# A change to a kernel

A Trainium2 kernel in raw Bass. Each change is traced through the code before it is run; then its result is given, and at the end why.

## The inputs

From the reference program:

~~~python
D_MODEL = 1024
BATCH = 1
SEQ = 512
DEPTH = 1
DEC_BATCH = 8
DEC_SEQ = 1
PAST_LEN = 4096
PAGE_SIZE = 128
N_META = 16
POOL_WIDTH = D_MODEL // 2
POOL_WINDOWS = (2, 4, 8, 16)
N_POOL_GROUPS = len(POOL_WINDOWS)
POOL_GROUP = POOL_WIDTH // N_POOL_GROUPS
POOL_STATE = max(POOL_WINDOWS) - 1
HEAD_DIM = 64
N_HEADS = (D_MODEL // 2) // HEAD_DIM
N_KV_HEADS = 2
GQA_GROUP = N_HEADS // N_KV_HEADS
ATTN_WIDTH = N_HEADS * HEAD_DIM
KV_WIDTH = N_KV_HEADS * HEAD_DIM
MIX_WIDTH = POOL_WIDTH + ATTN_WIDTH
IN_WIDTH = POOL_WIDTH + ATTN_WIDTH + 2 * KV_WIDTH
WINDOW = 128
BLOCK = 128
ROPE_DIM = HEAD_DIM // 4
ROPE_THETA = 500000.0
D_FF = ((8 * D_MODEL // 3 + 127) // 128) * 128
EPS = 1e-6
SCALE = HEAD_DIM ** -0.5
NEG_INF = -1e30
kernel_name = 'hymba_pool_swa_sink_macaron_step'
_drawn_inputs = setup_inputs
def setup_inputs(seed: int = 0) -> dict:
    key = jax.random.key(seed)
    ks = jax.random.split(key, 24)
    nrm = lambda k, shape, scale: scale * jax.random.normal(k, shape, jnp.float32)
    gain = lambda k, shape: 1.0 + 0.05 * jax.random.normal(k, shape, jnp.float32)
    n_win = min(WINDOW, PAST_LEN)
    return {
        'x_prompt': nrm(ks[0], (BATCH, SEQ, D_MODEL), 1.0),
        'x_sample': nrm(ks[1], (DEC_BATCH, DEC_SEQ, D_MODEL), 1.0),
        'state_pool': nrm(ks[2], (DEPTH, DEC_BATCH, POOL_STATE, POOL_WIDTH), 1.0),
        'cache_k': nrm(ks[3], (DEPTH, DEC_BATCH, n_win, N_KV_HEADS, HEAD_DIM), 1.0),
        'cache_v': nrm(ks[4], (DEPTH, DEC_BATCH, n_win, N_KV_HEADS, HEAD_DIM), 1.0),
        'meta_tokens': nrm(ks[5], (N_META, D_MODEL), 1.0),
        'ffn1_norm': gain(ks[6], (DEPTH, D_MODEL)),
        'ffn1_w_gate': nrm(ks[7], (DEPTH, D_MODEL, D_FF), D_MODEL ** -0.5),
        'ffn1_w_up': nrm(ks[8], (DEPTH, D_MODEL, D_FF), D_MODEL ** -0.5),
        'ffn1_w_down': nrm(ks[9], (DEPTH, D_FF, D_MODEL), D_FF ** -0.5),
        'mix_norm': gain(ks[10], (DEPTH, D_MODEL)),
        'w_in': nrm(ks[11], (DEPTH, D_MODEL, IN_WIDTH), D_MODEL ** -0.5),
        'q_norm': gain(ks[12], (DEPTH, HEAD_DIM)),
        'k_norm': gain(ks[13], (DEPTH, HEAD_DIM)),
        'attn_sinks': nrm(ks[14], (DEPTH, N_HEADS), 1.0),
        'pool_w': nrm(ks[15], (DEPTH, N_POOL_GROUPS, POOL_GROUP, POOL_GROUP), POOL_GROUP ** -0.5),
        'pool_scale': gain(ks[16], (DEPTH, POOL_WIDTH)),
        'w_out': nrm(ks[17], (DEPTH, MIX_WIDTH, D_MODEL), MIX_WIDTH ** -0.5),
        'ffn2_norm': gain(ks[18], (DEPTH, D_MODEL)),
        'ffn2_w_gate': nrm(ks[19], (DEPTH, D_MODEL, D_FF), D_MODEL ** -0.5),
        'ffn2_w_up': nrm(ks[20], (DEPTH, D_MODEL, D_FF), D_MODEL ** -0.5),
        'ffn2_w_down': nrm(ks[21], (DEPTH, D_FF, D_MODEL), D_FF ** -0.5),
    }
def setup_inputs(seed=0):
    import zlib
    import numpy as np
    out = dict(_drawn_inputs(seed))
    spreads = {}
    factors = {'q_norm': 8.0, 'attn_sinks': 8.0, 'ffn2_norm': 3.401}
    for name, (base, spread) in spreads.items():
        noise = np.random.default_rng([zlib.crc32(name.encode()), seed]).standard_normal(out[name].shape)
        drawn = base * np.exp(spread * noise) if base else spread * noise
        out[name] = __import__('jax').numpy.asarray(drawn.astype(out[name].dtype))
    for name, factor in factors.items():
        out[name] = (out[name] * factor).astype(out[name].dtype)
    return out
~~~

## The kernel

This version passes the check below. Parts that the changes do not touch are left out, as marked.

~~~python
import math
from contextlib import ExitStack
import numpy as np
import concourse.bass as bass
from concourse import mybir
ALU = mybir.AluOpType
ACT = mybir.ActivationFunctionType
F32 = mybir.dt.float32
F32R = mybir.dt.float32r
BF16 = mybir.dt.bfloat16
AX = mybir.AxisListType.X
P = 128
D = 1024
KD = D // P
F = 2816
KF = F // P
META, SEQ, NDEC = 16, 512, 8
TP = META + SEQ
NT = TP + NDEC
NH_ALL = NT // 2
NOUT = SEQ + NDEC
NH_OUT = NOUT // 2
HD = 64
HEADS, KVH = 8, 2
GQ = HEADS // KVH
WIN = 128
POOLW = 512
NG = 4
WINDOWS = (2, 4, 8, 16)
STATE = 15
BLKS = 6
PAD = (-META) % P
NBLK = (PAD + TP) // P
QT = SEQ // P
PAST = 4096
ROPE = HD // 4
# ... lines 37 to 40 left out
N_GAIN = G_K + 1
C_SINK = N_GAIN
C_DSINK = C_SINK + HEADS
C_IDENT = C_DSINK + 1
N_FIXED = C_IDENT + P
RAW = 3
PLAIN = (4, 1)
PARTS = ((4, 7, 7), (7, 7, 7))
TILES = (8, 7, 7)
AT = (0, 8, 15)
KC = KD // 2
BLK = KC * P
IN_UNITS, OUT_UNITS = 10, KD
U_A1 = 0
U_B1 = U_A1 + 2 * PLAIN[0]
U_IN = U_B1 + 3 * KD
U_OUT = U_IN + IN_UNITS
U_A2 = U_OUT + OUT_UNITS
U_B2 = U_A2 + 2 * PLAIN[1]
U_END = U_B2 + 3 * KD
PROD = {"P1": (0, 0), "P7": (1, 5), "P6": (2, 6), "P2": (3, 2), "P5": (4, 4), "P3": (5, 3), "P4": (6, 1)}
# ... lines 62 to 70 stand in the diff
    for b in (U_B1, U_B2):
        if b <= u < b + 3 * KD:
# ... lines 73 to 76 left out
def product_no(s, p, i, name):
    n, at = PARTS[s][p], 7 * unit_no(s, p)
# ... lines 79 to 88 left out
def build(nc, a):
    ctx = ExitStack()
    at = [0]
    base = (nc.sbuf_base + 31) // 32 * 32
    ARENA = (nc.sbuf_usable_end - base) // 32 * 32 - 32
    ctx.enter_context(nc.sbuf_tensor("arena", [P, ARENA // 4], F32))
    def place(name, shape, dt=F32, offset=None):
        size = int(np.prod(shape[1:])) * (2 if dt == BF16 else 4)
        size = (size + 31) // 32 * 32
        o = at[0] if offset is None else offset
        if offset is None:
            at[0] += size
            assert at[0] <= ARENA, (name, at[0])
        return nc.alloc_sbuf_tensor_at(name, list(shape), dt, offset=base + o), o + size
    xT, _ = place("xT", [P, KD, NT])
    xhi_at = at[0]
    xhi7, _ = place("xhi7", [P, KC, 7 * NH_ALL], F32R)
    xlo_at = at[0]
    xlo7, _ = place("xlo7", [P, KC, 7 * NH_ALL], F32R)
    xfull, _ = place("xfull", [P, KC, 7 * NH_ALL], offset=xlo_at)
    xhi, xhi_end = place("xhi", [P, KD, NT], F32R, offset=xhi_at)
    xlo, xlo_end = place("xlo", [P, KD, NT], F32R, offset=xlo_at)
    h_at = at[0]
    hhi, _ = place("hhi", [P, TILES[0], NT], F32R)
    hlo, _ = place("hlo", [P, TILES[0], NT], F32R)
# ... lines 114 to 117 left out
    wlo7, _ = place("wlo7", [P, 3, 7, BLK], F32R, offset=w_at)
    whi7_at = at[0]
    whi7, _ = place("whi7", [P, 2, 7, BLK], F32R)
# ... lines 121 to 123 left out
    wlo, o = place("wlo", [P, 2, KD, P], F32R, offset=o)
    assert o <= whi7_at
    rstd, _ = place("rstd", [P, NT])
# ... lines 127 to 137 stand in the diff
    ones, _ = place("ones", [P, 1])
    headsel, _ = place("headsel", [P, 2])
    nrm, _ = place("nrm", [P, 2, 2 * BLKS])
    qnrm, _ = place("qnrm", [P, 2, GQ * QT * KVH])
    dnrm, _ = place("dnrm", [HD, 2])
    eps64, _ = place("eps64", [P, 1])
    identb, _ = place("identb", [P, P], BF16)
    maskb, _ = place("maskb", [P, 2, 2 * P], BF16)
    eps, _ = place("eps", [P, 1])
    warm, _ = place("warm", [P, 1])
    dsum, _ = place("dsum", [P, NDEC])
    small, _ = place("small", [P, 2, 32])
    nsink, _ = place("nsink", [P, HEADS + 1])
    ngain, _ = place("ngain", [P, 3 * KD])
    gains, sink, ident = fixed[:, 0:N_GAIN], fixed[:, C_SINK:C_DSINK], fixed[:, C_IDENT:N_FIXED]
# ... lines 153 to 157 left out
    mhi, o = place("mhi", [P, KD, NOUT], F32R, offset=o)
    mlo, o = place("mlo", [P, KD, NOUT], F32R, offset=o)
    assert o <= h_end
# ... lines 161 to 167 stand in the diff
    sinT, o = place("sinT", [P, NT], offset=o)
    dq, o = place("dq", [P, NDEC, KVH, GQ], offset=o)
    assert o <= h_at
    o = whi7_at
    ckT, o = place("ckT", [P, NDEC, P], offset=o)
    cv, o = place("cv", [P, NDEC, P], offset=o)
    stT, o = place("stT", [P, NG, NDEC, STATE + 1], offset=o)
    kT, o = place("kT", [P, PAD + NT], offset=o)
# ... lines 176 to 178 left out
    up, o = place("up", [P, 2, 16 + NT], offset=o)
    wsum, o = place("wsum", [P, 2, 16 + NT], offset=o)
    dprobT, o = place("dprobT", [P, HD], offset=o)
    dprob, o = place("dprob", [HD, P], offset=o)
    assert o <= w_end, (o, w_end)
# ... lines 184 to 195 stand in the diff
    ps = ctx.enter_context(nc.psum_tensor("ps", [P, 8, 512], F32))
    pair = [ps[:, 0:2, :], ps[:, 2:4, :]]
# ... lines 198 to 204 stand in the diff
        return ps[:, xbank(s, p, i), 0:n]
    def pair_bank(s, p, i, n):
        return ps[:, xbank(s, p, i) + 1, 0:n]
    def single_bank(n):
        return ps[:, 4, 0:n]
    def sem(name):
        return ctx.enter_context(nc.semaphore(name))
# ... lines 212 to 217 left out
    unit_done = sem("unit_done")
    evacuated = sem("evacuated")
# ... lines 220 to 232 left out
    nsum_filled = sem("nsum_filled")
    root_ready = sem("root_ready")
    inv_ready = sem("inv_ready")
# ... lines 236 to 240 left out
    zg_ready = sem("zg_ready")
    partner_there = [sem("partner_there0"), sem("partner_there1")]
    zsq_read = sem("zsq_read")
    cos_ready = sem("cos_ready")
    sin_ready = sem("sin_ready")
    rot_ready = sem("rot_ready")
# ... lines 247 to 250 left out
    dq_ready = sem("dq_ready")
    dscores_filled = sem("dscores_filled")
# ... lines 253 to 258 stand in the diff
    pooled = sem("pooled")
    phi_ready = sem("phi_ready")
    plo_ready = sem("plo_ready")
    step = sem("step")
    newk_placed = sem("newk_placed")
# ... lines 264 to 266 left out
    prob_ready = sem("prob_ready")
    probs_turned = sem("probs_turned")
    probT_ready = sem("probT_ready")
    attended = sem("attended")
    ohi_ready = sem("ohi_ready")
    olo_ready = sem("olo_ready")
    dnmax_ready = sem("dnmax_ready")
    dexp_ready = sem("dexp_ready")
    dprob_ready = sem("dprob_ready")
    dohi_ready = sem("dohi_ready")
    dolo_ready = sem("dolo_ready")
# ... lines 278 to 311 left out
    E_MIX = E_B1 + 3 * KD
# ... lines 313 to 317 left out
    E_USE = {u: E_MIX + i for i, u in enumerate(PAIR_USES)}
    before = {}
    for i, u in enumerate(PAIR_USES):
        prev = [v for v in PAIR_USES[:i] if pair_of[v] == pair_of[u]]
        before[u] = E_USE[prev[-1]] + 1 if prev else E_MIX - 1 + pair_of[u]
    filled = {u: i + 1 for i, u in enumerate(extra)}
# ... lines 324 to 332 left out
    def x_pair(t, d, n):
        return t[:, d // 2, (d % 2) * 2 * n:(d % 2 + 1) * 2 * n]
# ... lines 335 to 351 stand in the diff
    @block.sync
    def _(sp):
        def load(c, src, at):
# ... lines 355 to 403 left out
        for dst, src in ((cosT[:], a["cos"]), (sinT[:], a["sin"]), (ckT[:], a["ck"]), (cv[:], a["cv"]),
                         (stT[:], a["state"]), (poolw[:], a["pool_w"])):
# ... lines 406 to 410 left out
        last = slice(PAD + TP - WIN, PAD + TP)
# ... lines 412 to 423 left out
        sp.wait_ge(pooled, NG)
        sp.dma_start(a["o_pp"], ulast[:]).then_inc(mix_sent, 16)
        sp.dma_start(a["o_ps"], stT[:]).then_inc(mix_sent, 16)
        for d in range(3, KD):
            load(U_OUT + d, a["w_out"], d * KD * P)
            if d == 4:
                sp.wait_ge(mix_sent, 16 * 6)
                sp.wait_ge(unit_done, U_OUT + 2)
# ... lines 432 to 436 left out
        for p in (1, 2):
            later_units(1, p, U_B2 + p * KD - 1)
# ... lines 439 to 445 stand in the diff
                kk = at(k) if at else k
                if wait_k:
                    wait_k(k)
                for w, lo in ((whi, 0), (whi, 1), (wlo, 0)):
# ... lines 450 to 457 stand in the diff
        def x_split(n):
            return lambda k, lo, h: x_pair(xlo7 if lo else xhi7, k, n)[:, h * n:(h + 1) * n]
        def columns(hi, lo_t, c0, n):
            return lambda k, lo, h: (lo_t if lo else hi)[:, k, c0 + h * n:c0 + (h + 1) * n]
# ... lines 462 to 466 left out
        def early(c, dst, pairs, n, wait, first=False, last=False):
# ... lines 468 to 488 left out
        def norm_spread(i, c0, n, inv):
            pe.wait_ge(inv_ready, inv)
            for b, (h, o) in enumerate(blocks(c0, n)):
                last = nc.tensor.transpose(nsum[:, h, o:o + P], nrm[:, 1, b:b + 1].to_broadcast([P, P]), ident[:, :])
            last.then_inc(spread, 1)
        def plain_products_1():
# ... lines 495 to 522 left out
            for f in (2, 3):
                for j in range(2):
                    pe.wait_ge(evacuated, E_A1 + 2 * f + j - (3 if f == 2 else 1))
                    plain(2 * f + j, pair[j])
        def plain_products_2():
# ... lines 528 to 530 left out
            def plain(j, ks=None, wait_k=None):
                if ks is None or ks[0] == 0:
                    pe.wait_ge(evacuated, E_A2 + j - 1)
                product(U_A2 + j, pair[j], KD, x_split(n), n, wait_k, ks, chunk)
# ... lines 535 to 541 stand in the diff
            n = STAGES[s]["n"]
            block, slot = PROD[name]
            dst = (chain_bank(s, p, i, n) if name in ("P1", "P6", "P5", "P3") else
                   pair_bank(s, p, i, n) if name in ("P7", "P4") else single_bank(n))
            first = name in ("P1", "P7", "P2")
            for pr in range(KC):
                cols = slice(pr * P, (pr + 1) * P)
# ... lines 549 to 604 left out
        def down(s, p, d, ks=None):
# ... lines 606 to 643 left out
        def project(m, ks=None, wait_k=None):
            name = MIX[m]
            if ks is None or ks[0] == 0:
                pe.wait_ge(evacuated, before[name])
            q = name[0] == "q"
            n = NH_OUT if q else NH_ALL
            product(U_IN + m, pair[pair_of[name]], KD, columns(xhi, xlo, META if q else 0, n), n, wait_k, ks)
        def k_sums():
            pe.wait_ge(zg_ready, 1)
# ... lines 653 to 657 left out
            last.then_inc(nsum_filled, 1)
        def k_spread():
            pe.wait_ge(inv_ready, 3)
            for b, (h, o) in enumerate(blocks(0, NH_ALL)):
                src = knrm[:, b, :]
                last = nc.tensor.transpose(nsum[:, h, o:o + P], src, ident[:, :])
            last.then_inc(spread, 1)
# ... lines 665 to 683 stand in the diff
        project(0, None, x_there)
        norm_sums(1, 0, NH_ALL)
        project(1, [0])
# ... lines 687 to 694 left out
        pe.wait_ge(evacuated, E_USE["v"] + 1)
        pe.wait_ge(pads_zero, 2)
        for b in range(NBLK):
            nc.tensor.transpose(flat[:, b * P:(b + 1) * P], vT[:, b * P:(b + 1) * P], ident[:, :])
# ... lines 699 to 713 stand in the diff
        def pool_map(g):
            dst = use(f"P{g}")
            pe.wait_ge(pooled, g + 1)
            for s in range(2):
                last = nc.tensor.matmul(dst[:, s, 0:NH_OUT], poolw[:, g, :], gate[:, s * NH_OUT:(s + 1) * NH_OUT],
# ... lines 719 to 736 stand in the diff
                                 maskb[:, min(t, 1):min(t, 1) + 1, :].to_broadcast([P, 2, 2 * P]), start=True,
                                 stop=False, skip_group_check=True)
            for k in (0, 2, 1, 3):
                g, j = head_of(i, k)
                rows = slice(g * HD, (g + 1) * HD)
# ... lines 742 to 745 left out
        def turn_probs(i):
            pe.wait_ge(prob_ready, i + 1)
            for b in range(2):
                for j in range(GQ):
                    last = nc.tensor.transpose(banks_of[i % 3][:, b, j * P:(j + 1) * P], prob[:, i % 2, j, b * P:(b + 1) * P],
# ... lines 751 to 757 stand in the diff
                    last = nc.tensor.matmul(banks_of[i % 3][g * HD:(g + 1) * HD, 0, 0:2 * P],
                                            tok[:, (t + b) * P + g * HD:(t + b) * P + (g + 1) * HD],
# ... lines 760 to 842 stand in the diff
        for p in range(3):
            part(1, p)
    @block.scalar
    def _(act):
# ... lines 847 to 849 left out
        def split_hi(c):
# ... lines 851 to 854 left out
            nc.scalar.copy(whi[:, c % 2, 0:t, :], raw[:, c % RAW, 0:t, :]).then_inc(whi_ready, 1)
# ... lines 856 to 1041 left out
        def split_next(m):
            split_hi(U_IN + m + 2)
        def spread_z(x):
            c0, n = (0, NH_ALL) if x == 0 else (META, NH_OUT)
            act.wait_ge(evacuated, E_USE[MIX[x + (x > 0)]] + 1)
# ... lines 1047 to 1056 stand in the diff
            if x:
                sq_x = nc.scalar.activation(dzsq[:, :, x - 1], gate[:, TP:NT], ACT.Square)
            sq_x.then_inc(zg_ready, 1)
            act.wait_ge(zg_ready, x + 1)
            act.wait_ge(pads_zero, 5)
            half = ROPE // 2
            for h in range(0, P, HD):
                for to, src in ((h, h + half), (h + half, h)):
                    act.dma_start(partner[to:to + half, x % 2, c0:c0 + 2 * n],
                                  zg[src:src + half, x % 2, c0:c0 + 2 * n]).then_inc(partner_there[x % 2], 16)
        def exps(i):
            act.wait_ge(nmax_ready, i + 1)
            if i >= 2:
                act.wait_ge(probs_turned, i - 1)
            s = i % 2
            for j in range(GQ):
                nc.scalar.activation(prob[:, s, j, :], banks_of[i % 3][:, j // 2, (j % 2) * 2 * P:(j % 2 + 1) * 2 * P],
                                     ACT.Exp, scale=qscale(i, j), bias=small[:, s, 4 + j:5 + j],
                                     accum_out=small[:, s, 12 + j:13 + j])
            nc.scalar.activation(small[:, s, 16:20], small[:, s, 8:12], ACT.Exp).then_inc(exp_ready, 1)
        def out_probT(i):
# ... lines 1078 to 1088 stand in the diff
        def pool_hi(g):
            act.wait_ge(evacuated, E_USE[f"P{g}"] + 1)
            nc.scalar.copy(mhi[:, g, :], pooled_out[:, :]).then_inc(phi_ready, 1)
        split_next(0)
        spread_z(0)
        split_next(1)
        root(nrm[:, 0, :], nsum[:, 0, 0:2 * BLKS], HD, 3).then_inc(root_ready, 1)
        split_next(2)
# ... lines 1097 to 1138 stand in the diff
            x_hi(x_pair(xhi7, d, NH_OUT), d, 2, META, NH_OUT)
            square(2, d, META, NH_OUT)
# ... lines 1141 to 1159 left out
    def _(dve):
# ... lines 1161 to 1295 left out
        def invert(i, dst, src):
            dve.wait_ge(root_ready, i)
            nc.vector.reciprocal(dst, src).then_inc(inv_ready, 1)
# ... lines 1299 to 1431 left out
        def split_next(m):
            split_lo(U_IN + m + 2)
# ... lines 1434 to 1441 left out
        def rotate(x):
            c0, n = (0, NH_ALL) if x == 0 else (META, NH_OUT)
            cols = slice(c0, c0 + 2 * n)
            if x:
                dve.wait_ge(rot_ready, x)
            dve.wait_ge(partner_there[x % 2], 16 * 2 * KVH * (x // 2 + 1))
            nc.vector.tensor_tensor(sq[:, cols], partner[:, x % 2, cols], sinT[:, cols], ALU.mult
                                    ).then_inc(sin_ready, 1)
            if x == 0:
                dve.wait_ge(rot_ready, 1)
                dve.wait_ge(spread, 3)
                nc.vector.tensor_tensor(halves(kT[:, PAD:PAD + NT], n), halves(hid[:, cols], n), nsum[:, :, 0:n],
                                        ALU.mult).then_inc(qk_ready, 1)
# ... lines 1455 to 1469 left out
        def pool_out(g):
            dve.wait_ge(pair_filled, filled[f"P{g}"])
            if g:
                dve.wait_ge(plo_ready, g)
            nc.vector.tensor_scalar(halves(pooled_out[:, :], NH_OUT), pair[0][:, :, 0:NH_OUT],
                                    gains[:, G_POOL + g:G_POOL + g + 1], None, ALU.mult).then_inc(evacuated, 1)
        def take_u(g):
            if g >= 2:
                dve.wait_ge(pair_filled, filled[f"P{g - 2}"])
                dve.wait_ge(summed, summed_at[g - 2])
            scaled(6 + g, up[:, g % 2, 16:16 + NT], 0, NH_ALL)
        def maxima(i):
            s = i % 2
            dve.wait_ge(scored, KVH * (i + 1))
            sc = banks_of[i % 3].rearrange("p s (j k) -> p (s j) k", k=2 * P)
            chain(nc.vector.tensor_reduce(small[:, s, 0:4], sc, AX, ALU.max))
            chain(nc.vector.tensor_tensor(two_by_two(small[:, s, 28:32]), two_by_two(small[:, s, 0:4]), qscale(i),
                                          ALU.mult))
            chain(nc.vector.scalar_tensor_tensor(out=two_by_two(small[:, s, 4:8]), in0=two_by_two(small[:, s, 28:32]),
                                                 scalar=-1.0, in1=step_sinks(nsink[:, 0:HEADS], i), op0=ALU.mult,
                                                 op1=ALU.min))
            nc.vector.tensor_tensor(two_by_two(small[:, s, 8:12]), two_by_two(small[:, s, 4:8]), step_sinks(sink, i),
                                    ALU.add).then_inc(nmax_ready, 1)
        def normalise(i):
            s = i % 2
            dve.wait_ge(exp_ready, i + 1)
            chain(nc.vector.tensor_tensor(small[:, s, 20:24], small[:, s, 12:16], small[:, s, 16:20], ALU.add))
            chain(nc.vector.reciprocal(small[:, s, 24:28], small[:, s, 20:24]))
            for j in range(GQ):
                last = nc.vector.tensor_scalar(prob[:, s, j, :], prob[:, s, j, :], small[:, s, 24 + j:25 + j], None,
# ... lines 1500 to 1506 stand in the diff
                                    mhi[:, c:c + 2, t * P:(t + 1) * P].bitcast(F32), ALU.subtract
                                    ).then_inc(olo_ready, 1)
# ... lines 1509 to 1512 left out
        dve.wait_ge(root_ready, 3)
        chain(nc.vector.reciprocal(nrm[:, 1, :], nrm[:, 0, :]))
        nc.vector.tensor_copy(knrm[:, :, :].rearrange("p b (g e) -> p (b g) e", g=KVH),
                              nrm[:, 1, :].rearrange("p (c o) -> p c o", o=1).to_broadcast([P, KVH * BLKS, HD])
                              ).then_inc(inv_ready, 1)
# ... lines 1518 to 1524 left out
        nc.vector.tensor_copy(tok[:, vals], tokps[:, vals]).then_inc(tok_ready, 1)
        nc.vector.tensor_copy(tok[0:NDEC, new], tokps[0:NDEC, new]).then_inc(tok_ready, 1)
# ... lines 1527 to 1609 stand in the diff
            nc.vector.tensor_tensor(x_d, outpair[d % 2][:, :, 0:NH_OUT], x_d, ALU.add).then_inc(evacuated, 1)
            split_lo(U_OUT + d + 2)
# ... lines 1612 to 1618 left out
            if d % 2:
                t_lo(1, d // 2, NH_OUT)
# ... lines 1621 to 1627 stand in the diff
        plain_hid(1, 0, pair[1])
        hid_lo(1, 0, 0)
# ... lines 1630 to 1632 left out
    def _(pool):
        pool.wait_ge(unit_done, U_IN)
        nc.gpsimd.memset(kT[:, 0:PAD], 0.0).then_inc(pads_zero, 1)
        nc.gpsimd.memset(vT[:, 0:PAD], 0.0).then_inc(pads_zero, 1)
        nc.gpsimd.memset(up[:, :, 0:16], 0.0).then_inc(pads_zero, 1)
# ... lines 1638 to 1654 stand in the diff
                src = dst
        pool.wait_ge(pads_zero, 4)
        pool.wait_ge(mixin_loaded, 16 * 6)
        for x in range(5):
            cols = slice(0 if x == 0 else META, NT)
            pool.wait_ge(zg_ready, x + 1)
            if x == 1:
# ... lines 1662 to 1669 stand in the diff
            nc.gpsimd.tensor_tensor(dst, hid[:, cols], sq[:, cols], ALU.add).then_inc(rot_ready, 1)
            pool.wait_ge(rot_ready, x + 1)
        pool.wait_ge(pads_zero, 6)
        for g in range(KVH):
            rows = slice(g * HD, (g + 1) * HD)
            nc.gpsimd.tensor_copy(dq[rows, :, g, :], qT[rows, :, SEQ:NOUT].rearrange("p j b -> p b j")
                                  ).then_inc(dq_ready, 1)
            pool.wait_ge(dq_ready, g + 1)
        def pool_lo(g):
# ... lines 1679 to 1696 stand in the diff
    eye = np.eye(P, dtype=np.float32)
    half = ROPE // 2
# ... lines 1699 to 1716 left out
    src = lambda name, *shape: _np.asarray(inputs[name]).reshape(shape)
# ... lines 1718 to 1743 left out
        both = [units(src(f"ffn{i}_w_{w}", D, F), KD, 1) for w in ("gate", "up")]
        both = _np.concatenate(both, 2).reshape(P, KF, 2, KC, 2, P)
# ... lines 1746 to 1764 left out
~~~

## The check

Each version is built for the chip and then run in the instruction-level simulator with its race detector on. The run must end, and the outputs must be finite and agree with the reference within bounds. A version can fail by a data race, a semaphore race, a deadlock, NaN or inf, wrong values, a read of memory that it has not written, or a refusal by the build. The simulator fills memory that was never written with NaN and refuses most reads of bytes that still belong to an earlier tile.

## Change 1, to the kernel above

~~~diff
--- before.py
+++ after.py
@@ -62,9 +62,9 @@
 FIRST_STEP = ("P1", "P7", "P6", "P2", "P5")
 LATER_STEP = ("P1", "P7", "P3", "P6", "P4", "P2", "P5")
 MIX = ["k", "v", "q0", "q1", "q2", "q3", "u0", "u1", "u2", "u3"]
-PAIR_USES = ["k", "v", "q0", "q1", "q2", "q3", "u0", "u1", "P0", "u2", "P1", "u3", "P2", "so", "P3"]
-PAIR1 = {"v", "q1", "q3", "u1"}
-NORM_AT = (1, 2, 5)
+PAIR_USES = ["k", "v", "q0", "q1", "q2", "q3", "u0", "u1", "P0", "u2", "P1", "u3", "P2", "P3"]
+PAIR1 = {"v", "q1", "q3"}
+NORM_AT = (1, 2, 6)
 SQSUM_AT = (0, KD - 1, 2 * (KD - 1))
 WARM = 7
 def tiles_of(u):
@@ -127,11 +127,14 @@
     gate, _ = place("gate", [P, NT])
     act_gate, _ = place("act_gate", [P, NT])
     hid, _ = place("hid", [P, NT])
+    upn_at = at[0]
     upn, _ = place("upn", [P, NT])
     p1c, _ = place("p1c", [P, NH_ALL])
     u2c, _ = place("u2c", [P, 2, NH_ALL])
     u4c, _ = place("u4c", [P, NH_ALL])
-    t4, _ = place("t4", [P, KC, NH_ALL])
+    t4, t4_end = place("t4", [P, KC, NH_ALL])
+    prob, prob_end = place("prob", [P, 2, GQ, 2 * P], offset=upn_at)
+    assert prob_end <= t4_end
     sq, _ = place("sq", [P, NT])
     sqsum, _ = place("sqsum", [P, NT])
     fixed, _ = place("fixed", [P, N_FIXED])
@@ -161,7 +164,6 @@
     zg, o = place("zg", [P, 2, NT], offset=xhi_end)
     zsq, o = place("zsq", [P, 2, NT], offset=o)
     partner, o = place("partner", [P, 2, NT], offset=o)
-    prob, _ = place("prob", [P, 2, GQ, 2 * P], offset=xhi_end)
     assert o <= xlo_at
     qT, o = place("qT", [P, GQ, NOUT], offset=xlo_end)
     cosT, o = place("cosT", [P, NT], offset=o)
@@ -184,12 +186,12 @@
     o = w_at
     tok, o = place("tok", [P, (NBLK + 1) * P], offset=o)
     knrm, _ = place("knrm", [P, BLKS, P], offset=o)
-    dscore, _ = place("dscore", [HD, P], offset=o)
     probT, o = place("probT", [P, 2, GQ * P], offset=o)
     dscoreT, o = place("dscoreT", [P, HD], offset=o)
     dout, o = place("dout", [P, NDEC, GQ], offset=o)
     dsmall, o = place("dsmall", [HD, 8], offset=o)
     dzsq, o = place("dzsq", [P, NDEC, GQ], offset=o)
+    dscore, o = place("dscore", [HD, P], offset=o)
     assert o <= raw_at
     ybuf, _ = place("ybuf", [P, 2, NOUT], offset=xhi_at)
     pooled_out = act_gate[:, 0:NOUT]
@@ -198,7 +200,7 @@
     nsum = ps[:, 4:6, :]
     turn = ps[:, 6:8, :]
     banks_of = [ps[:, 2:4, :], ps[:, 4:6, :], ps[:, 6:8, :]]
-    outpair = [ps[:, 0:2, :], ps[:, 6:8, :]]
+    outpair = pair
     def xbank(s, p, i):
         return 0 if (PARTS[s][p] - 1 - i) % 2 else 6
     def chain_bank(s, p, i, n):
@@ -253,6 +255,8 @@
     dscores_kept = sem("dscores_kept")
     dprobs_filled = sem("dprobs_filled")
     dprobs_kept = sem("dprobs_kept")
+    douts_filled = sem("douts_filled")
+    douts_kept = sem("douts_kept")
     warmed = sem("warmed")
     pair_filled = sem("pair_filled")
     summed = sem("summed")
@@ -335,17 +339,18 @@
     def tokens(t, pr, slot, n, slots=1):
         return t[:, pr, slot * n:(slot + slots) * n]
     def head_of(i, k):
-        return k // 2, 2 * (i % 2) + k % 2
+        return k // 2, 2 * (i // QT) + k % 2
     def two_by_two(v):
         return v.rearrange("p (g j) -> p g j", g=KVH)
     def step_sinks(v, i):
-        return two_by_two(v)[:, :, 2 * (i % 2):2 * (i % 2) + 2]
+        return two_by_two(v)[:, :, 2 * (i // QT):2 * (i // QT) + 2]
     def qscale(i, k=None):
         if k is not None:
             g, j = head_of(i, k)
-            c = (j * QT + i // 2) * KVH + g
+            c = (j * QT + i % QT) * KVH + g
             return qnrm[:, 1, c:c + 1]
-        return qnrm[:, 1, :].rearrange("p (j t g) -> p g j t", j=GQ, t=QT)[:, :, 2 * (i % 2):2 * (i % 2) + 2, i // 2]
+        return qnrm[:, 1, :].rearrange("p (j t g) -> p g j t", j=GQ, t=QT)[
+            :, :, 2 * (i // QT):2 * (i // QT) + 2, i % QT]
     def squares(d):
         return (sq, hid)[d % 2] if d else sqsum
     block = ctx.enter_context(nc.Block())
@@ -439,7 +444,8 @@
             downs(1, p)
     @block.tensor
     def _(pe):
-        def product(c, dst, tiles, x, n, wait_k=None, ks=None, at=None):
+        def product(c, dst, tiles, x, n, wait_k=None, ks=None, at=None, end=None):
+            end = tiles - 1 if end is None else end
             if ks is None or ks[0] == 0:
                 pe.wait_ge(wlo_ready, c + 1)
             for k in ks or range(tiles):
@@ -450,8 +456,8 @@
                     for h in range(2):
                         last = nc.tensor.matmul(dst[:, h, 0:n], w[:, c % 2, kk, :], x(k, lo, h),
                                                 start=(k == 0 and w is whi and not lo),
-                                                stop=(k == tiles - 1 and w is wlo))
-            if not ks or ks[-1] == tiles - 1:
+                                                stop=(k == end and w is wlo))
+            if not ks or ks[-1] == end:
                 last.then_inc(unit_done, 1)
         def chunk(k):
             return (k % 2) * KC + k // 2
@@ -535,7 +541,7 @@
             plain(0, None, x_there)
             norm_sums(2, META, n)
             plain(1, [0, 1])
-            norm_spread(2, META, n, 5)
+            norm_spread(2, META, n, 6)
             plain(1, [2, 3, 4, 5, 6, 7])
             pe.wait_ge(rstd_ready, 3)
         def unit_product(s, p, i, name):
@@ -665,19 +671,19 @@
         def q_sums(j):
             if j == 0:
                 pe.wait_ge(tok_ready, 2)
+            elif j == 2:
+                pe.wait_ge(probT_ready, 1)
             pe.wait_ge(zg_ready, j + 2)
             for t in range(QT):
                 c = (j * QT + t) * KVH
-                last = nc.tensor.matmul(nsum[:, 0, c:c + KVH], zsq[:, (j + 1) % 2, META + t * P:META + (t + 1) * P],
+                last = nc.tensor.matmul(nsum[:, j // 2, c:c + KVH], zsq[:, (j + 1) % 2, META + t * P:META + (t + 1) * P],
                                  headsel[:, :], start=True, stop=True)
             if j == GQ - 1:
                 for g in range(KVH):
                     rows = slice(g * HD, (g + 1) * HD)
                     last = nc.tensor.matmul(nsum[g * NDEC * GQ:(g + 1) * NDEC * GQ, 1, 0:1], dzsq[rows, :, :],
                                             headsel[rows, g:g + 1], start=True, stop=True)
-                last.then_inc(nsum_filled, 1)
-            else:
-                last.then_inc(zsq_read, 1)
+            last.then_inc(nsum_filled if j % 2 else zsq_read, 1)
         def x_there(k):
             pe.wait_ge(xlo_ready, KD + k + 1)
         half = [[0, 1, 2, 3], [4, 5, 6, 7]]
@@ -699,15 +705,11 @@
         nc.tensor.transpose(flat[0:NDEC, NBLK * P:(NBLK + 1) * P], vT[:, PAD + TP:PAD + NT], ident[:, :]
                             ).then_inc(tok_filled, 1)
         project(3, half[1])
-        project(4, half[0])
+        project(4, [0, 1])
         q_sums(0)
-        project(4, half[1])
-        project(5, half[0])
+        project(4, [2, 3, 4])
         q_sums(1)
-        project(5, half[1])
-        project(6, half[0])
-        q_sums(2)
-        project(6, half[1])
+        project(4, [5, 6, 7])
         def use(name):
             pe.wait_ge(evacuated, before[name])
             return pair[pair_of[name]]
@@ -719,18 +721,24 @@
                                         start=True, stop=True)
             last.then_inc(pair_filled, 1)
         def scores(i):
-            t = i // 2
-            if i < 2:
+            t = i % QT
+            if i == 0:
                 pe.wait_ge(masks_made, 1)
-                pe.wait_ge(rot_ready, 5)
+                pe.wait_ge(rot_ready, 3)
                 pe.wait_ge(root_ready, 4)
-                pe.wait_ge(evacuated, E_USE["u1"] + 1)
             elif i == 2:
-                pe.wait_ge(dscores_kept, 2)
-            else:
+                pe.wait_ge(evacuated, E_USE["q3"] + 1)
+            elif i > 2:
                 pe.wait_ge(olo_ready, i - 2)
             if i == 3:
+                pe.wait_ge(root_ready, 5)
+            elif i == 4:
+                pe.wait_ge(rot_ready, 5)
+                pe.wait_ge(dscores_kept, 2)
+            elif i == 6:
                 pe.wait_ge(dprobs_kept, 1)
+            elif i == 7:
+                pe.wait_ge(douts_kept, 1)
             dst = [banks_of[i % 3][:, j // 2, (j % 2) * 2 * P:(j % 2 + 1) * 2 * P] for j in range(GQ)]
             for g in range(KVH):
                 nc.tensor.matmul(banks_of[i % 3][:, g, :], identb[:, :],
@@ -751,7 +759,7 @@
                                                ident[:, :])
             last.then_inc(probs_turned, 1)
         def attend(i):
-            t = i // 2
+            t = i % QT
             pe.wait_ge(probT_ready, i + 1)
             for b in range(2):
                 for g in range(KVH):
@@ -760,83 +768,92 @@
                                             probT[:, b, g * 2 * P:(g + 1) * 2 * P], start=(b == 0), stop=(b == 1))
                     if b:
                         last.then_inc(attended, 1)
-        def decode_scores(bs):
-            if bs[0] == 0:
-                pe.wait_ge(newk_placed, 1)
-                pe.wait_ge(dq_ready, KVH)
-            for b in bs:
-                last = nc.tensor.matmul(turn[:, 0, b * HEADS:(b + 1) * HEADS], ckT[:, b, :], dq[:, b, :, :],
+        def decode_scores():
+            pe.wait_ge(newk_placed, 1)
+            pe.wait_ge(dq_ready, KVH)
+            pe.wait_ge(probT_ready, 2)
+            for b in range(NDEC):
+                last = nc.tensor.matmul(turn[:, 1, b * HEADS:(b + 1) * HEADS], ckT[:, b, :], dq[:, b, :, :],
                                         start=True, stop=True)
-            if bs[-1] == NDEC - 1:
-                last.then_inc(dscores_filled, 1)
+            last.then_inc(dscores_filled, 1)
         def decode_turn():
             pe.wait_ge(dscores_kept, 1)
-            nc.tensor.transpose(turn[0:HD, 0, 0:P], dscoreT[:, :], ident[:, :]).then_inc(dscores_filled, 1)
+            nc.tensor.transpose(turn[0:HD, 1, 0:P], dscoreT[:, :], ident[:, :]).then_inc(dscores_filled, 1)
         def decode_turn_back():
             pe.wait_ge(dprob_ready, 1)
-            pe.wait_ge(probT_ready, 1)
-            nc.tensor.transpose(banks_of[0][:, 1, 0:HD], dprob[:, :], ident[0:HD, 0:HD]).then_inc(dprobs_filled, 1)
+            pe.wait_ge(probT_ready, 4)
+            nc.tensor.transpose(nsum[:, 1, 0:HD], dprob[:, :], ident[0:HD, 0:HD]).then_inc(dprobs_filled, 1)
         def decode_attend():
-            dst = use("so")
             pe.wait_ge(newv_placed, 16 * NDEC)
+            pe.wait_ge(dprobs_kept, 1)
+            pe.wait_ge(probT_ready, 5)
             by_row = dprobT[:, :].rearrange("p (g b j) -> p g b j", g=KVH, b=NDEC)
             for b in range(NDEC):
-                last = nc.tensor.matmul(dst[:, 0, b * HEADS:(b + 1) * HEADS], cv[:, b, :], by_row[:, :, b, :],
+                last = nc.tensor.matmul(turn[:, 1, b * HEADS:(b + 1) * HEADS], cv[:, b, :], by_row[:, :, b, :],
                                         start=True, stop=True)
-            last.then_inc(pair_filled, 1)
-        project(7, half[0])
-        q_sums(3)
-        project(7, half[1])
-        pool_map(0)
-        scores(0)
-        scores(1)
-        for k in range(4):
-            project(8, [k])
-            decode_scores([2 * k, 2 * k + 1])
-        project(8, [4, 5])
-        decode_turn()
-        project(8, [6, 7])
+            last.then_inc(douts_filled, 1)
         def out_product(d, ks=None):
             if ks is None or ks[0] == 0:
                 if d == 0:
                     pe.wait_ge(evacuated, E_OUT)
                 elif d == 1:
-                    pe.wait_ge(olo_ready, 2 * QT - 2)
+                    pe.wait_ge(olo_ready, 6)
                 else:
                     pe.wait_ge(evacuated, E_OUT + d - 1)
-            def pooled_there(k):
-                if d == 1 and k < NG - 1:
-                    pe.wait_ge(plo_ready, k + 1)
-            product(U_OUT + d, outpair[d % 2], KD, columns(mhi, mlo, 0, NH_OUT), NH_OUT, pooled_there, ks)
-        for i in range(2 * QT):
-            turn_probs(i)
-            if i + 2 < 2 * QT:
-                scores(i + 2)
-            elif i == 6:
-                out_product(1, [0, 1, 2])
-            else:
-                pool_map(3)
-            attend(i)
-            if i == 0:
-                decode_turn_back()
-                pool_map(1)
-            elif i == 1:
-                project(9, [0, 1, 2])
-            elif i == 2:
-                project(9, [3, 4])
-            elif i == 3:
-                project(9, [5, 6, 7])
-            elif i == 4:
-                pool_map(2)
-            elif i == 5:
-                decode_attend()
-            elif i == 7:
-                out_product(0, [0, 1, 2])
-        pe.wait_ge(plo_ready, NG)
-        pe.wait_ge(dolo_ready, 1)
-        pe.wait_ge(olo_ready, 2 * QT)
-        out_product(0, [3, 4, 5, 6, 7])
-        out_product(1, [3, 4, 5, 6, 7])
+            def mixed_there(k):
+                if d < 2:
+                    pe.wait_ge(*((plo_ready, k + 1) if k < NG else (dolo_ready, 1) if k < NG + 2 else
+                                 (olo_ready, 2 * QT)))
+            product(U_OUT + d, outpair[d % 2], KD, columns(mhi, mlo, 0, NH_OUT), NH_OUT, mixed_there, ks,
+                    end=NG - 1 if d < 2 else None)
+        project(5)
+        scores(0)
+        scores(1)
+        project(6, half[0])
+        turn_probs(0)
+        scores(2)
+        attend(0)
+        q_sums(2)
+        q_sums(3)
+        project(6, half[1])
+        turn_probs(1)
+        scores(3)
+        attend(1)
+        decode_scores()
+        project(7, [0, 1, 2, 3, 4])
+        decode_turn()
+        project(7, [5, 6, 7])
+        turn_probs(2)
+        scores(4)
+        pool_map(0)
+        attend(2)
+        project(8, half[0])
+        turn_probs(3)
+        scores(5)
+        attend(3)
+        decode_turn_back()
+        project(8, half[1])
+        turn_probs(4)
+        scores(6)
+        pool_map(1)
+        attend(4)
+        decode_attend()
+        project(9, half[0])
+        turn_probs(5)
+        scores(7)
+        attend(5)
+        project(9, half[1])
+        turn_probs(6)
+        pool_map(2)
+        attend(6)
+        turn_probs(7)
+        out_product(1, [0, 1, 4, 5])
+        attend(7)
+        pool_map(3)
+        out_product(1, [2, 6, 7])
+        out_product(0, [0, 1, 4, 5, 2, 6, 7])
+        out_product(0, [3])
+        out_product(1, [3])
         for d in range(2, KD):
             out_product(d)
         plain_products_2()
@@ -1047,10 +1064,10 @@
             if x >= 2:
                 act.wait_ge(sin_ready, x - 1)
                 act.wait_ge(cos_ready, x - 1)
-                if x == 2:
-                    act.wait_ge(nsum_filled, 3)
+                if x == 3:
+                    act.wait_ge(zsq_read, 1)
                 else:
-                    act.wait_ge(zsq_read, x - 2)
+                    act.wait_ge(nsum_filled, 3 + (x == 4))
             nc.scalar.activation(zg[:, x % 2, c0:c0 + 2 * n], gate[:, c0:c0 + 2 * n], ACT.Copy,
                                  scale=gains[:, G_Q + (x == 0):G_Q + (x == 0) + 1])
             sq_x = nc.scalar.activation(zsq[:, x % 2, c0:c0 + 2 * n], gate[:, c0:c0 + 2 * n], ACT.Square)
@@ -1078,11 +1095,9 @@
             act.wait_ge(probs_turned, i + 1)
             if i >= 1:
                 act.wait_ge(attended, KVH * i)
-            else:
-                act.wait_ge(dexp_ready, 1)
             nc.scalar.copy(probT[:, :, :], banks_of[i % 3][:, :, :]).then_inc(probT_ready, 1)
         def out_hi(i):
-            t, c = i // 2, NG + 2 * (i % 2)
+            t, c = i % QT, NG + 2 * (i // QT)
             act.wait_ge(attended, KVH * (i + 1))
             nc.scalar.copy(mhi[:, c:c + 2, t * P:(t + 1) * P],
                            banks_of[i % 3][:, 0, 0:2 * P].rearrange("p (j q) -> p j q", j=2)).then_inc(ohi_ready, 1)
@@ -1097,42 +1112,57 @@
         spread_z(1)
         split_next(3)
         spread_z(2)
+        def q_root(r):
+            cols = slice(r * QT * KVH * 2, (r + 1) * QT * KVH * 2)
+            act.wait_ge(nsum_filled, 4 + r)
+            return nc.scalar.activation(qnrm[:, 0, cols], nsum[:, r, cols], ACT.Sqrt, scale=1.0, bias=eps64[:, 0:1])
+        q_root(0).then_inc(root_ready, 1)
         split_next(4)
         spread_z(3)
-        split_next(5)
+        exps(0)
         spread_z(4)
-        split_next(6)
-        act.wait_ge(nsum_filled, 4)
-        nc.scalar.activation(qnrm[:, 0, :], nsum[:, 0, 0:GQ * QT * KVH], ACT.Sqrt, scale=1.0, bias=eps64[:, 0:1])
+        out_probT(0)
+        exps(1)
+        out_hi(0)
+        q_root(1)
         nc.scalar.activation(dnrm[:, 0:1], nsum[0:HD, 1, 0:1], ACT.Sqrt, scale=1.0, bias=eps64[0:HD, 0:1]
                              ).then_inc(root_ready, 1)
-        split_next(7)
-        exps(0)
-        exps(1)
+        split_next(5)
+        out_probT(1)
+        exps(2)
+        out_hi(1)
+        split_next(6)
+        exps(3)
+        out_probT(2)
         act.wait_ge(dnmax_ready, 1)
         nc.scalar.activation(dprob[:, :], dscore[:, :], ACT.Exp, scale=dnrm[:, 1:2], bias=dsmall[:, 1:2],
                              accum_out=dsmall[:, 3:4])
         nc.scalar.activation(dsmall[:, 4:5], dsmall[:, 2:3], ACT.Exp).then_inc(dexp_ready, 1)
+        out_hi(2)
+        split_next(7)
+        exps(4)
+        out_probT(3)
         pool_hi(0)
-        for i in range(2 * QT):
-            out_probT(i)
-            if i == 2:
-                split_next(8)
-            elif i == 5:
-                split_next(9)
-            out_hi(i)
-            if i + 2 < 2 * QT:
-                exps(i + 2)
-            if i == 0:
-                pool_hi(1)
-            elif i == 4:
-                pool_hi(2)
-            if i == 6:
-                act.wait_ge(evacuated, E_USE["so"] + 1)
-                nc.scalar.copy(mhi[:, NG:NG + GQ, SEQ:NOUT], dout[:, :, :].rearrange("p b j -> p j b")
-                               ).then_inc(dohi_ready, 1)
-            elif i == 7:
-                pool_hi(3)
+        out_hi(3)
+        exps(5)
+        out_probT(4)
+        split_next(8)
+        out_hi(4)
+        pool_hi(1)
+        exps(6)
+        out_probT(5)
+        act.wait_ge(douts_kept, 1)
+        nc.scalar.copy(mhi[:, NG:NG + GQ, SEQ:NOUT], dout[:, :, :].rearrange("p b j -> p j b")
+                       ).then_inc(dohi_ready, 1)
+        out_hi(5)
+        exps(7)
+        split_next(9)
+        out_probT(6)
+        pool_hi(2)
+        out_hi(6)
+        out_probT(7)
+        out_hi(7)
+        pool_hi(3)
         for d in range(KD):
             split_hi(U_OUT + d + 2)
             act.wait_ge(evacuated, E_OUT + d + 1)
@@ -1500,7 +1530,7 @@
                                                ALU.mult)
             last.then_inc(prob_ready, 1)
         def out_lo(i):
-            t, c = i // 2, NG + 2 * (i % 2)
+            t, c = i % QT, NG + 2 * (i // QT)
             dve.wait_ge(ohi_ready, i + 1)
             nc.vector.tensor_tensor(mlo[:, c:c + 2, t * P:(t + 1) * P],
                                     banks_of[i % 3][:, 0, 0:2 * P].rearrange("p (j q) -> p j q", j=2),
@@ -1527,83 +1557,91 @@
         take_z(2)
         split_next(3)
         rotate(1)
+        nc.vector.tensor_copy(ckT[:, :, WIN - 1], kT[:, PAD + TP:PAD + NT]).then_inc(newk_placed, 1)
+        rotate(2)
+        dve.wait_ge(root_ready, 4)
+        half_q = QT * KVH * 2
+        nc.vector.reciprocal(qnrm[:, 1, 0:half_q], qnrm[:, 0, 0:half_q]).then_inc(inv_ready, 1)
         take_z(3)
         split_next(4)
-        rotate(2)
+        dve.wait_ge(inv_ready, 4)
+        maxima(0)
+        rotate(3)
+        maxima(1)
         take_z(4)
-        split_next(5)
-        rotate(3)
+        normalise(0)
+        rotate(4)
+        maxima(2)
+        normalise(1)
+        out_lo(0)
         dve.wait_ge(pads_zero, 3)
         take_u(0)
-        split_next(6)
-        nc.vector.tensor_copy(ckT[:, :, WIN - 1], kT[:, PAD + TP:PAD + NT]).then_inc(newk_placed, 1)
-        dve.wait_ge(zg_ready, 5)
-        pool_mean(0)
-        rotate(4)
-        dve.wait_ge(root_ready, 4)
-        nc.vector.reciprocal(qnrm[:, 1, :], qnrm[:, 0, :])
+        dve.wait_ge(root_ready, 5)
+        nc.vector.reciprocal(qnrm[:, 1, half_q:2 * half_q], qnrm[:, 0, half_q:2 * half_q])
         nc.vector.reciprocal(dnrm[:, 1:2], dnrm[:, 0:1]).then_inc(inv_ready, 1)
-        dve.wait_ge(inv_ready, 4)
-        take_u(1)
-        split_next(7)
-        pool_out(0)
-        maxima(0)
-        maxima(1)
-        normalise(0)
+        split_next(5)
+        maxima(3)
         dve.wait_ge(dscores_filled, 1)
         for g in range(KVH):
             last = nc.vector.tensor_copy(
                 dscoreT[:, g * NDEC * GQ:(g + 1) * NDEC * GQ].rearrange("p (b j) -> p b j", b=NDEC),
-                turn[:, 0, 0:HD].rearrange("p (b h) -> p b h", b=NDEC)[:, :, g * GQ:(g + 1) * GQ])
+                turn[:, 1, 0:HD].rearrange("p (b h) -> p b h", b=NDEC)[:, :, g * GQ:(g + 1) * GQ])
         last.then_inc(dscores_kept, 1)
+        dve.wait_ge(zg_ready, 5)
+        pool_mean(0)
+        normalise(2)
+        out_lo(1)
+        split_next(6)
         dve.wait_ge(dscores_filled, 2)
-        nc.vector.tensor_copy(dscore[:, :], turn[0:HD, 0, 0:P]).then_inc(dscores_kept, 1)
+        nc.vector.tensor_copy(dscore[:, :], turn[0:HD, 1, 0:P]).then_inc(dscores_kept, 1)
         dve.wait_ge(dscores_kept, 2)
+        dve.wait_ge(inv_ready, 5)
         chain(nc.vector.tensor_reduce(dsmall[:, 0:1], dscore[:, :], AX, ALU.max))
         chain(nc.vector.tensor_tensor(dsmall[:, 7:8], dsmall[:, 0:1], dnrm[:, 1:2], ALU.mult))
         chain(nc.vector.scalar_tensor_tensor(out=dsmall[:, 1:2], in0=dsmall[:, 7:8], scalar=-1.0,
                                              in1=ndsink, op0=ALU.mult, op1=ALU.min))
         nc.vector.tensor_tensor(dsmall[:, 2:3], dsmall[:, 1:2], dsink, ALU.add).then_inc(dnmax_ready, 1)
-        pool_mean(1)
+        take_u(1)
+        normalise(3)
+        pool_out(0)
+        maxima(4)
+        out_lo(2)
         dve.wait_ge(dexp_ready, 1)
         chain(nc.vector.tensor_tensor(dsmall[:, 5:6], dsmall[:, 3:4], dsmall[:, 4:5], ALU.add))
         chain(nc.vector.reciprocal(dsmall[:, 6:7], dsmall[:, 5:6]))
         nc.vector.tensor_scalar(dprob[:, :], dprob[:, :], dsmall[:, 6:7], None, ALU.mult).then_inc(dprob_ready, 1)
+        pool_mean(1)
+        split_next(7)
+        normalise(4)
+        maxima(5)
+        out_lo(3)
+        dve.wait_ge(dprobs_filled, 1)
+        nc.vector.tensor_copy(dprobT[:, :], nsum[:, 1, 0:HD]).then_inc(dprobs_kept, 1)
         take_u(2)
-        for i in range(2 * QT):
-            if i == 6:
-                pool_mean(3)
-            elif i == 7:
-                pool_out(3)
-            if i + 1 < 2 * QT:
-                normalise(i + 1)
-            if i == 5:
-                maxima(7)
-                split_next(9)
-                out_lo(i)
-                dve.wait_ge(pair_filled, filled["so"])
-                for g in range(KVH):
-                    rows = slice(g * HD, (g + 1) * HD)
-                    last = nc.vector.tensor_copy(dout[rows, :, :],
-                                                 pair[0][rows, 0, 0:HD].rearrange("p (b h) -> p b h", b=NDEC)[
-                                                     :, :, g * GQ:(g + 1) * GQ])
-                last.then_inc(evacuated, 1)
-            if i + 2 < 2 * QT and i != 5:
-                maxima(i + 2)
-            if i == 0:
-                dve.wait_ge(dprobs_filled, 1)
-                nc.vector.tensor_copy(dprobT[:, :], banks_of[0][:, 1, 0:HD]).then_inc(dprobs_kept, 1)
-            if i != 5:
-                out_lo(i)
-            if i == 0:
-                pool_out(1)
-                pool_mean(2)
-            elif i == 2:
-                split_next(8)
-            elif i == 3:
-                take_u(3)
-            elif i == 4:
-                pool_out(2)
+        normalise(5)
+        pool_out(1)
+        maxima(6)
+        split_next(8)
+        out_lo(4)
+        dve.wait_ge(douts_filled, 1)
+        for g in range(KVH):
+            rows = slice(g * HD, (g + 1) * HD)
+            last = nc.vector.tensor_copy(dout[rows, :, :],
+                                         turn[rows, 1, 0:HD].rearrange("p (b h) -> p b h", b=NDEC)[
+                                             :, :, g * GQ:(g + 1) * GQ])
+        last.then_inc(douts_kept, 1)
+        pool_mean(2)
+        normalise(6)
+        maxima(7)
+        out_lo(5)
+        take_u(3)
+        split_next(9)
+        normalise(7)
+        pool_out(2)
+        out_lo(6)
+        out_lo(7)
+        pool_mean(3)
+        pool_out(3)
         for d in range(KD):
             dve.wait_ge(unit_done, U_OUT + d + 1)
             x_d = halves(xT[:, d, META:NT], NH_OUT)
@@ -1621,7 +1659,7 @@
             if d == 4:
                 weight_sums(1, 0, 0)
                 weight_lo(1, 0, 0, 0)
-        invert(5, nrm[:, 1, 0:BLKS], nrm[:, 0, 0:BLKS])
+        invert(6, nrm[:, 1, 0:BLKS], nrm[:, 0, 0:BLKS])
         weight_lo(1, 0, 0, 2)
         dve.wait_ge(rstd_ready, 3)
         plain_gate(1, 0, pair[0])
@@ -1638,17 +1676,13 @@
         nc.gpsimd.memset(wsum[:, :, 0:16], 0.0).then_inc(pads_zero, 1)
         nc.gpsimd.memset(partner[:, :, :], 0.0).then_inc(pads_zero, 1)
         nc.gpsimd.memset(dq[:, :, :, :], 0.0).then_inc(pads_zero, 1)
-        after_probs = {(2, 0): 2, (3, 0): 6, (3, 2): 7}
-        def window_sums(g, first=0, last=None):
-            if first == 0:
-                pool.wait_ge(evacuated, E_USE[f"u{g}"] + 1)
-                if g:
-                    pool.wait_ge(pooled, g)
-            src = wsum[:, (2 * g - first + 1) % 2, :] if first else up[:, g % 2, :]
-            for s in range(first, g + 1 if last is None else last):
+        def window_sums(g):
+            pool.wait_ge(evacuated, E_USE[f"u{g}"] + 1)
+            if g:
+                pool.wait_ge(pooled, g)
+            src = up[:, g % 2, :]
+            for s in range(g + 1):
                 dst = wsum[:, (2 * g - s) % 2, :]
-                if (g, s) in after_probs:
-                    pool.wait_ge(prob_ready, after_probs[g, s])
                 nc.gpsimd.tensor_tensor(dst[:, 16:16 + TP], src[:, 16:16 + TP],
                                         src[:, 16 - (1 << s):16 + TP - (1 << s)], ALU.add).then_inc(summed, 1)
                 pool.wait_ge(summed, summed_at[g] - g + s)
@@ -1662,8 +1696,6 @@
                 pool.wait_ge(qk_ready, 1)
             nc.gpsimd.tensor_tensor(hid[:, cols], zg[:, x % 2, cols], cosT[:, cols], ALU.mult
                                     ).then_inc(cos_ready, 1)
-            if x == 4:
-                window_sums(0)
             pool.wait_ge(cos_ready, x + 1)
             pool.wait_ge(sin_ready, x + 1)
             dst = hid[:, :] if x == 0 else qT[:, x - 1, :]
@@ -1679,18 +1711,16 @@
             pool.wait_ge(phi_ready, g + 1)
             nc.gpsimd.tensor_tensor(mlo[:, g, :], pooled_out[:, :], mhi[:, g, :].bitcast(F32), ALU.subtract
                                     ).then_inc(plo_ready, 1)
+        window_sums(0)
         window_sums(1)
-        pool.wait_ge(dprob_ready, 1)
         pool_lo(0)
         window_sums(2)
-        pool.wait_ge(prob_ready, 3)
         pool_lo(1)
-        window_sums(3, 0, 2)
-        pool_lo(2)
-        window_sums(3, 2)
         pool.wait_ge(dohi_ready, 1)
         nc.gpsimd.tensor_tensor(mlo[:, NG:NG + GQ, SEQ:NOUT], dout[:, :, :].rearrange("p b j -> p j b"),
                                 mhi[:, NG:NG + GQ, SEQ:NOUT].bitcast(F32), ALU.subtract).then_inc(dolo_ready, 1)
+        window_sums(3)
+        pool_lo(2)
         pool_lo(3)
     ctx.close()
 def constants():
~~~

### Trace

1. Hunks in order.
- `PAIR_USES` drops "so"; `PAIR1` drops "u1"; `NORM_AT` ends in 6.
- `prob` moves from `xhi_end` to `upn_at`.
- `dscore` gets its own bytes after `dzsq`.
- `outpair` becomes `pair`: banks 0-1 and 2-3.
- New semaphores `douts_filled`, `douts_kept`.
- `head_of`, `step_sinks`, `qscale`: step i now means t = i % 4, head half = i // 4.
- `product` gets `end`; `norm_spread` waits for 6.
- `q_sums` writes `nsum[:, j // 2]` and signals per half.
- `scores`, `decode_scores`, `decode_turn_back` and `decode_attend` get new waits. Decode uses `turn[:, 1]` (bank 7) and `nsum[:, 1]` (bank 5).
- Scalar, Vector and Pool schedules are rewritten; the `after_probs` waits go.

2. Use order of the pairs. Vector takes z(3), z(4), u0, u1, P0, u2, P1, u3, P2, P3. Tensor projects 4, 5, 6, 7, maps 0, projects 8, maps 1, projects 9, maps 2, maps 3. Both match the new `PAIR_USES`, so `evacuated` counts name the right use. `u1` on pair 0 waits for u0 through `before`.

3. Space. `prob` takes 2·4·256·4 = 8192 bytes. `upn` to `t4` is 2144 + 1072 + 2144 + 1072 + 4288 = 10720, so `assert prob_end <= t4_end` holds. `wsum` no longer shares bytes with `prob`, because `prob` has left the `xhi_end` region, and that accounts for dropping `after_probs`. `dscore` adds 512 bytes below `raw_at`, whose value is left out; growth is small.

4. Counts of the norms. `nsum_filled` reaches 3 after k, 4 after `q_sums(1)` and 5 after `q_sums(3)`; `q_root(0)` and `q_root(1)` wait for 4 and 5. `root_ready` goes 4, 5, then 6; `inv_ready` goes 4, 5, then 6 at `invert(6, ...)`. `norm_spread(2, META, n, 6)` agrees. Columns: j = 0, 1 fill bank 4 columns 0-15, and j = 2, 3 fill bank 5 columns 16-31; `cols` in `q_root` matches.

5. Step-to-bank map. The unchanged line is `banks_of = [ps[:, 2:4, :], ps[:, 4:6, :], ps[:, 6:8, :]]`. Steps 0, 3, 6 use banks 2-3 (pair 1); steps 1, 4, 7 use 4-5 (`nsum`); steps 2, 5 use 6-7 (`turn`). Do the new waits fit that map?

6. Step 0. Tensor runs `project(5)`, which writes q3 into `pair[1]`, banks 2-3, then `scores(0)`, which writes all of banks 2-3. The i == 0 waits are `masks_made` 1, `rot_ready` 3 and `root_ready` 4. The wait `evacuated, E_USE["q3"] + 1` stands under `elif i == 2`, whose banks are 6-7. Vector runs `maxima(0)` and `maxima(1)` before `take_z(4)`. `maxima(0)` waits for `scored` 2, which comes from `scores(0)`. So q3 is always overwritten before its evacuation, and `take_z(4)` picks up scores. This overwrite is ordered by `scored`, so as a Tensor/Vector pair it gives wrong values, not a race. In addition, `exps(0)` on Scalar may read banks 2-3 beside that Vector read, with no wait between the two: `exps(0)` waits only for `nmax_ready` 1. The Trainium skill's PSUM page counts even two reads by different engines on one bank and quadrant as a collision.

7. Step 1. `scores(1)` fills banks 4-5; bank 5 holds four-hundred-odd and more columns for j = 2, 3 (all 512). `root_ready` 4 covers the earlier `q_root(0)` read. Next on Tensor: `project(6, half[0])`, `turn_probs(0)`, `scores(2)`, `attend(0)`, `q_sums(2)`. The last writes `nsum[:, 1, 16:24]`, bank 5, inside the scores of step 1. Its waits are `probT_ready` 1 and `zg_ready` 4. What orders it against the readers?

8. Vector's `maxima(1)` stands before `normalise(0)`, whose `prob_ready` 1 leads through `turn_probs(0)` and `out_probT(0)` to `probT_ready` 1; that read is closed. Scalar's order is `exps(0)`, `spread_z(4)`, `out_probT(0)`, `exps(1)`. `exps(1)` reads `banks_of[1]`, banks 4-5, after the instruction that raises `probT_ready` to 1. `q_sums(2)` therefore waits for something issued before the read, not for the read.

9. Could another wait close it? `zg_ready` 4 and 5 come from `spread_z(3)` and `spread_z(4)`, both before `exps(1)`. `scores(2)` waits for q3's evacuation, by `take_z(4)`, which needs nothing from `exps(1)`. `attend(0)` waits for `probT_ready` 1 again. The first Tensor wait that depends on `exps(1)` is `prob_ready` 2 in `turn_probs(1)`, after `q_sums(3)`. So Tensor's write of bank 5 and Scalar's read of bank 5, same bytes, have no order. This is a data race and a bank conflict on every build, since no semaphore path exists.

10. Later places. `decode_scores` writes bank 7 after `probT_ready` 2. Step 2's scores are in banks 6-7, and `exps(2)` stands after `out_probT(1)` on Scalar. Nothing orders that read before the decode write: the same fault. `decode_turn_back` writes bank 5 after `probT_ready` 4, while step 4's scores sit in 4-5 from `scores(4)`. `exps(4)` precedes `out_probT(3)` on Scalar, but `turn_probs(4)` and the Vector copy of `dprobT` need care too.

11. Output product. `out_product(1, [0, 1, 4, 5])` writes `pair[1]`, banks 2-3, after `olo_ready` 6. Under the map, `attend(6)` has just put its result in bank 2, and `out_lo(6)` raises `olo_ready` to 7. `mixed_there` for k = 0 waits only for `plo_ready` 1. Step 6's result can be overwritten while `out_hi(6)` or `out_lo(6)` reads it.

12. Remaining changes. The k order 0, 1, 4, 5, 2, 6, 7, 3 starts at k = 0 and stops at `end` = 3, and `unit_done` rises for d = 0 and then for d = 1; that is consistent. k = 6, 7 wait for `olo_ready` 8. `dout` is written before `douts_kept` and Scalar waits for it. Pool's `dohi_ready` wait stands before `window_sums(3)`, and Scalar reaches that copy without needing u3, so no cycle shows.

13. Weighing. No deadlock appears ahead of step 1. The lost q3 would give wrong values at the end of the run, but bank accesses that nothing orders arise during it: `exps(1)` against `q_sums(2)` certainly, then `exps(2)` against `decode_scores`, and `out_product(1)` against step 6. The race detector should report one of these before outputs are compared. The forecast is a data race in PSUM.

Verdict before the run: it fails with a data race (chance of passing: 3 in 100).

### Result

The version failed with a data race.

~~~text
PsumBankConflict: PSUM bank conflict (core 0): DVE READ(ps) and the earlier Activation READ(ps) both use PSUM bank 2, partitions 0-31, and nothing orders them: the earlier instruction is Activation instruction #289 and engine DVE is only synchronized with Activation instructions through #283.
Prior Instruction I-8891 : ACT Activation out=[dt.float32@prob_72_set+256:[[2048, 128], [1, 256]], dt.float32@small_87_set+13:[[64, 128], [1, 1]]] in=[dt.float32@ps_set+1280:[[4096, 128], [1, 256]], dt.float32@small_87_set+5:[[64, 128], [1, 1]], dt.float32@qnrm_79_set+40:[[64, 128], [1, 1]], 0] func=ActivationFunctionType.Exp 
Current Instruction I-10801 : DVE TensorTensor wait:S[unit_done]>=38 out=[dt.float32@gate_64_set+16:[[536, 128], [1, 520]]] in=[dt.float32@ps_set+1024:[[4096, 128], [512, 2], [1, 260]], dt.float32@rstd_63_set+16:[[536, 128], [1, 520]]] op=AluOpType.mult  update:S[evacuated]++1
~~~

## Trying a fix

Step 6 found it: DVE I-10801 is `take_z(4)` (`unit_done` 38, q3), and Activation I-8891 is `exps(0)`, j = 1, both in bank 2. The waits in `scores` fit steps starting at `nsum`, `turn`, `pair[1]`; `banks_of` must be rotated, which also mends steps 7-11.

~~~diff
--- before.py
+++ after.py
@@ -200,5 +200,5 @@
     nsum = ps[:, 4:6, :]
     turn = ps[:, 6:8, :]
-    banks_of = [ps[:, 2:4, :], ps[:, 4:6, :], ps[:, 6:8, :]]
+    banks_of = [ps[:, 4:6, :], ps[:, 6:8, :], ps[:, 2:4, :]]
     outpair = pair
     def xbank(s, p, i):
~~~

Step 2 now takes banks 2-3 and already waits for q3's evacuation. `q_sums(2)` and `decode_turn_back` reach bank 5 after `probT_ready` 1 and 4; the decode writes to bank 7 follow 2 and 5. `olo_ready` 6 frees banks 2-3 for `out_product(1)`. No count or space changes. The risk is a left-out line, such as a use of `flat`, or a later fault that the early stop hid. Chance of passing: 88 in 100.

The patched version passed the check.

The run confirms that the rotated `banks_of` alone is enough for this check. The patched version was not run on a chip. The patch cures the fault and gives up no printed part of the change: `project(5)` still stands before `scores(0)`, and no wait is added. The body of `take_z` is left out, so naming it for I-10801 rests on the message.

## Why change 1 failed

The deciding rule comes from the message and from the Trainium skill's PSUM page: reads by two engines on one bank and quadrant at the same time collide and mostly return wrong data.

In the passing kernel the same map was safe. `scores(0)` came after `project(7)` with a wait for `E_USE["u1"]`, and `exps(0)` stood after `spread_z(4)`.

A chip would be harmed (not run), by the lost q3 as well.

The trace in hindsight. The forecast was right. Steps 5 and 6 decided it: they name the overlap with q3 and the pair `exps(0)` and `take_z(4)`.

Step 13 puts `exps(1)` against `q_sums(2)` first; the message names step 6's pair.

Step 3 is false in "`wsum` no longer shares bytes with `prob`". The printed chain for `wsum` starts at `o = whi7_at` and ends under `assert o <= w_end`, while the old `prob` lay at `xhi_end`, below `xlo_at`. Only left-out lines could make them overlap, so the reason given for dropping `after_probs` was a guess. Its sum 10720 also omits the rounding in `place`: 1072 becomes 1088 twice, which gives 10752; the assert holds either way.

The conflicts of step 9, of `decode_scores` in step 10 and of step 11 hold by the code but were not reported. For `decode_turn_back`, step 10 itself places `exps(4)` before `out_probT(3)`, so `probT_ready` 4 covers that read even under the failing map. The open pair there is `turn_probs(4)` and the Vector copy into `dprobT`, both on bank 5: `turn_probs(4)` waits for `prob_ready` 5, which `normalise(4)` raises before that copy. The patched version lacks the conflicts: `probT_ready` 1, 2, 4 and 5 and `olo_ready` 6 each fit its new map.

To carry over. When attention steps are reordered over rotating PSUM banks, list for each step the bank pair and its previous tenant, and check that the engine that takes the bank has waited, at that step or earlier, for something that comes after that tenant's last read. Count two reads by Vector and Scalar of one bank and quadrant as a conflict when nothing orders them.
